# A change to a kernel

A Trainium2 kernel in raw Bass. Each change is traced through the code before it is run; then its result is given, and at the end why.

## The inputs

From the reference program:

~~~python
D_MODEL = 1024
BATCH = 1
SEQ = 512
DEPTH = 2
GRID_W = 64
CTX_LEN = 256
EPS = 1e-6
POOL_WINDOWS = (2, 4, 8, 16)
POOL_GROUPS = len(POOL_WINDOWS)
POOL_GROUP_DIM = D_MODEL // 8
POOL_WIDTH = POOL_GROUPS * POOL_GROUP_DIM
SGU_HEADS = 4
SGU_HEAD_DIM = D_MODEL // 8
SGU_WIDTH = SGU_HEADS * SGU_HEAD_DIM
CHUNK = 128
AB_IN = 2 * POOL_WIDTH + 3 * SGU_WIDTH
AB_MIX = POOL_WIDTH + SGU_WIDTH
FNET_HEADS = 4
FNET_HEAD_DIM = D_MODEL // 8
FNET_WIDTH = FNET_HEADS * FNET_HEAD_DIM
MLA_HEADS = 8
QK_NOPE = 64
QK_ROPE = 32
V_DIM = 64
Q_LORA = D_MODEL // 4
KV_LORA = D_MODEL // 8
MLA_WIDTH = MLA_HEADS * V_DIM
CD_IN = 2 * FNET_WIDTH + Q_LORA + KV_LORA + QK_ROPE + MLA_WIDTH
CD_MIX = FNET_WIDTH + MLA_WIDTH
ROPE_AXIS = QK_ROPE // 2
ROPE_BASE = 10000.0
Q_BLOCK = 128
ALPHA = (2 * DEPTH) ** 0.25
BETA = (8 * DEPTH) ** -0.25
N_EVEN = (DEPTH + 1) // 2
N_ODD = DEPTH // 2
CHUNK_2 = 64
HEAD_DIM = 64
N_HEADS_TOTAL = D_MODEL // HEAD_DIM
N_HEADS_B = N_HEADS_TOTAL // 4
def setup_inputs(seed=0):
    out = dict(first_inputs(seed))
    for name, value in second_inputs(seed + 1).items():
        if name != "x":
            out[name + "_2"] = value
    return out
def setup_inputs(seed=0):
    import zlib
    import numpy as np
    out = dict(_drawn_inputs(seed))
    spreads = {}
    factors = {'ctx': 8.0,
     'c_ctx': 5.279,
     'ab_b_mod': 8.0,
     'ab_pool_scale': 8.0,
     'ab_sgu_b': 8.0,
     'cd_b_mod': 8.0,
     'cd_q_norm': 8.0,
     'cd_kv_norm': 8.0,
     'cd_w_q_up': 6.632,
     'diff_lambda_k1_2': 8.0,
     'rel_bias_2': 2.681}
    for name, (base, spread) in spreads.items():
        noise = np.random.default_rng([zlib.crc32(name.encode()), seed]).standard_normal(out[name].shape)
        drawn = base * np.exp(spread * noise) if base else spread * noise
        out[name] = __import__('jax').numpy.asarray(drawn.astype(out[name].dtype))
    for name, factor in factors.items():
        out[name] = (out[name] * factor).astype(out[name].dtype)
    return out
~~~

## The kernel

This version passes the check below. Parts that the changes do not touch are left out, as marked.

~~~python
from contextlib import ExitStack
import math
import numpy as np
import concourse.bass as bass
from concourse import mybir
F32 = mybir.dt.float32
F32R = mybir.dt.float32r
ACT = mybir.ActivationFunctionType
ALU = mybir.AluOpType
AX = mybir.AxisListType
P = 128
D = 1024
# ... lines 13 to 16 left out
NT = L // P
NC = LC // P
BANK = 512
EPS = 1e-6
# ... lines 21 to 24 left out
FF = 2816
FT = FF // P
# ... lines 27 to 29 left out
NEG = -1e30
# ... lines 31 to 40 left out
NVEC = sum(k for _, k in VECS)
# ... lines 42 to 80 left out
    def __init__(self, sem, step=1):
        self.sem, self.step, self.count, self.values = sem, step, 0, {}
    def mark(self, event):
        self.count += self.step
        self.values[event] = self.count
        return self.sem, self.step
# ... lines 87 to 198 left out
def build(nc, A, out):
    ctx = ExitStack()
    names = [0]
    def sb(scope, name, shape, dt=F32):
        names[0] += 1
        return scope.enter_context(nc.sbuf_tensor(f"{name}_{names[0]}", shape, dt))
    with ctx:
        signals = []
        def signal(name, step=1):
            signals.append(Signal(ctx.enter_context(nc.semaphore(name)), step))
# ... lines 209 to 216 left out
        count_landed, post_g_landed = signal("inv_count_landed", 16), signal("post_g_landed", 16)
# ... lines 218 to 222 left out
        psum_full = signal("psum_full")
        w_hi_made, silu_c_made, mod_row_made = signal("w_hi_made"), signal("silu_c_made"), signal("mod_row_made")
        scaled_act, h_hi_made, ab_kept = signal("scaled_by_act"), signal("h_hi_made"), signal("ab_kept")
        gb_silu, gate_row_made, normed = signal("gb_silu_made"), signal("gate_row_made"), signal("normed")
        cd_kept, squared, f_cs_made = signal("cd_kept"), signal("squared"), signal("f_cs_made")
# ... lines 228 to 239 left out
        biased, residual, kept_dve = signal("variance_biased"), signal("residual_step"), signal("latent_kept_by_dve")
# ... lines 241 to 247 left out
        pool_biased = signal("mean_biased_by_pool")
        consts_set, zeroed, pooled = signal("consts_set"), signal("pool_in_zeroed"), signal("pooled")
        rsqrt_made, ln_made, masked = (signal(n) for n in ("rsqrt_made", "ln_made", "band_masked"))
        bank_of, freed = {}, {}
        psum = ctx.enter_context(nc.psum_tensor("psum", [P, 8 * BANK], F32))
        def bank(b, n=BANK, off=0):
            return psum[:, b * BANK + off:b * BANK + off + n]
        def full(event, n=BANK, off=0):
            return bank(bank_of.get(event, 0), n, off)
        def rows(event, p0, p1, n=BANK, off=0):
            b = bank_of.get(event, 0)
            return psum[p0:p1, b * BANK + off:b * BANK + off + n]
        raw = [sb(ctx, "raw", [P, 2048]) for _ in range(2)]
# ... lines 261 to 263 left out
        w_split = [(sb(ctx, "w_hi", [P, 2048], F32R), sb(ctx, "w_lo", [P, 2048], F32R)) for _ in range(2)]
        X = sb(ctx, "X", [P, NT, D])
# ... lines 266 to 270 left out
        main_plain = [sb(plain_scope, "h_plain", [P, KT, L]) for _ in range(2)][1]
        plain_scope.close()
        main_hi = sb(ctx, "h_hi", [P, KT, L], F32R)
        main_lo = sb(ctx, "h_lo", [P, KT, L], F32R)
        cols = sb(ctx, "cols", [P, NVEC])
# ... lines 276 to 281 stand in the diff
        work = [sb(ctx, "work", [P, BANK]) for _ in range(3)]
        stats = sb(ctx, "stats", [P, 32])
        ctx_parts = ExitStack()
        ctx_hi, ctx_lo = sb(ctx_parts, "ctx_hi", [P, KT, LC], F32R), sb(ctx_parts, "ctx_lo", [P, KT, LC], F32R)
        ctx_parts.close()
# ... lines 287 to 290 left out
        wide = [sb(ctx, "wide", [P, D]) for _ in range(2)]
        post_g, pre_g = sb(ctx, "post_g", [P, D]), sb(ctx, "pre_g", [P, D])
# ... lines 293 to 299 left out
        gate_rows = sb(first, "gate_rows", [P, 2, D])
        mod_row = [sb(first, "mod_row", [P, CW]) for _ in range(2)]
        ctx_scope, ab = ExitStack(), ExitStack()
        CTX = sb(ctx_scope, "CTX", [P, NC, D])
        x_turned = X[:, :, :].rearrange("p q (j n) -> p (q j) n", j=2)
# ... lines 305 to 317 left out
        v_norm = sb(ab, "v_norm", [P, 6, BANK])
# ... lines 319 to 328 left out
        cd = ExitStack()
# ... lines 330 to 464 left out
        def stat(kind, i, a, b):
            t, width, base, n = {"rms": (stats, 3, 0, 4), "turn": (stats, 3, 12, 4), "v": (stats_first, 9, 0, 24),
                                 "ln": (stats_first, 16, 0, 10), "latent": (stats_first, 2, 160, 10), "mla": (stats_first, 4, 180, 16),
                                 "band": (stats_mix, 3, 0, 24), "diff": (stats_mix, 7, 72, 16), "ob": (stats_mix, 8, 184, 4)}[kind]
            return t[:, base + width * (i % n) + a:base + width * (i % n) + b]
# ... lines 470 to 515 left out
        def sync_program(sp):
            loaded = [0]
            def raws_to(end):
                while loaded[0] < min(end + 1, len(PLAN)):
# ... lines 520 to 533 left out
                    if c > 1:
                        before = key_of[c - 2]
                        if before[0] == "mod":
                            sp.wait_ge(*psum_full["modp", before[1]])
                        else:
                            sp.wait_ge(*w_lo_made[before])
# ... lines 540 to 548 left out
            sp.dma_start(cols[:, :], A["l_columns"]).then_inc(*cols_landed.mark("all"))
            sp.dma_start(ident[:, :], A["k_ident"]).then_inc(*ident_landed.mark("all"))
            for p in range(4):
                for n in (p, p + 4):
                    sp.dma_start(mod_w[n][:, :, :], mod_chunk("ab_w_mod", n * CW)).then_inc(*mod_landed[n].mark(n))
                sp.dma_start(X[:, p, :], A["l_x_turned"][p]).then_inc(*x_landed[p].mark("turned"))
# ... lines 555 to 557 left out
            def plain_tokens():
                sp.wait_ge(*scaled_act["xs", 3, 0])
                sp.wait_ge(*part_made["sum", ("xs", 3, 1)])
                for t in range(NT):
                    sp.dma_start(X[:, t, :], A["x"][0, t * P:(t + 1) * P, :]).then_inc(*x_landed[t].mark("all"))
                sp.wait_ge(*scaled_act["xt", NT + 1, 0])
                sp.wait_ge(*part_made["sum", ("xt", NT + 1, 1)])
                sp.dma_start(CTX[:, :, :], A["ctx"][0].rearrange("(t p) d -> p t d", p=P)).then_inc(*ctx_landed.mark("all"))
            def late(m):
                s = m % 3 if m < 12 else 0
                before = m - 1 if m > 12 else m - 3
                sp.wait_ge(*psum_full["modp", 8 + before if m > 2 else 7])
# ... lines 570 to 632 left out
            def gains(s, layer):
                g = A["mix_post_g_2"] if s[0] == "mix" else A[f"ffn{s[1]}_post_g_2"]
                sp.dma_start(post_g[:, :], g[layer].partition_broadcast(P)).then_inc(*post_g_landed.mark(s))
# ... lines 636 to 642 left out
            before = None
            for layer in range(DEPTH):
                for s in (("ffn", 1, layer), ("mix", layer), ("ffn", 2, layer)):
                    begin = CHUNK["mix_in", layer, 0] if s[0] == "mix" else CHUNK["gate", s[1], layer, 0]
                    if s[0] == "ffn":
                        raws_to(begin + 4)
                        sp.wait_ge(*residual["scaled", before or "cd", NT - 1])
                        gains(s, layer)
                    if s[0] == "mix":
                        raws_to(begin + 3)
                        sp.wait_ge(*psum_full["y", before, NT - 1])
# ... lines 654 to 660 stand in the diff
                        for i, name in enumerate(("q1", "k1", "q2", "k2")):
                            sp.dma_start(lam[:, i, :], A[f"diff_lambda_{name}_2"][layer].partition_broadcast(P)).then_inc(*lam_landed.mark(layer))
                        raws_to(CHUNK[s, 3])
                        sp.wait_ge(*weighed["sum", s, 4 * NT - 1])
                        gains(s, layer)
                    before = s
            raws_to(len(PLAN))
            for t in range(NT):
                sp.wait_ge(*residual["x", before, t])
                sp.dma_start(out[0, t * P:(t + 1) * P, :], X[:, t, :]).then_inc(*stored.mark("all"))
            sp.wait_ge(*stored["all"])
        def tensor_program(pe):
            holder = {}
            rot = Ring(range(8))
            def claim(b, event):
                if b in holder:
                    pe.wait_ge(*freed.get(holder[b], (psum_full.sem, 1)))
# ... lines 678 to 729 left out
            def rms_turn(s, t):
                for h in range(2):
                    b = claim(2 * t + h, ("rt", s, t, h))
                    if h == 0:
                        pe.wait_ge(*residual["scaled", s, t])
# ... lines 735 to 750 left out
            def down(s, nk, hi, lo, ready, follow):
                chunks = nk // 2
                last = [chunks - TAIL + c for c in range(TAIL)]
                for c in range(chunks - TAIL):
                    begin((s, c))
                    for i in range(NT):
                        m = down_part(s, nk, hi, lo, c, i, i * P, ready, c == 0)
                    done(m, ("chunk", s, c))
                    end((s, c))
                for i in range(NT):
                    order = last if i or chunks == TAIL else [last[0], last[2], last[3], last[1]]
                    for n, c in enumerate(order):
                        if i == 0:
                            pe.wait_ge(*w_lo_made[s, c])
                        m = down_part(s, nk, hi, lo, c, i, i * P, ready, chunks == TAIL and n == 0)
                        if s == "cd" and i == n == 0:
                            attn_turns()
                        if n == TAIL - 1:
                            done(m, ("y", s, i))
                        elif i == NT - 1:
                            done(m, ("tail", s, c))
                        if i == NT - 1:
                            end((s, c))
                    if i and follow:
                        follow(i - 1)
                rot.at = 0
# ... lines 777 to 1338 left out
            before = "cd"
            for layer in range(DEPTH):
# ... lines 1341 to 1343 left out
                before = ("ffn", 2, layer)
        def scalar_program(act):
# ... lines 1346 to 1394 left out
            def turn(kind, t, hi, off, scale, shift):
# ... lines 1396 to 1400 left out
                for k in range(4):
                    m = act.activation(wv[:, k, :], src[:, k, :], ACT.Identity, scale=scale[:, k:k + 1], bias=shift[:, k:k + 1])
                    if k == 3:
                        m.then_inc(*scaled_act.mark(event))
                if kind != "xt":
                    freed[event] = scaled_act[event]
                act.wait_ge(*scaled_act[event])
                act.activation(tokens(hi, slice(0, 4), off, P), wv, ACT.Copy).then_inc(*h_hi_made.mark(event))
# ... lines 1409 to 1411 left out
                act.activation(tokens(hi, slice(4, 8), off, P), wv, ACT.Copy).then_inc(*h_hi_made.mark(event))
# ... lines 1413 to 1415 left out
            def gate_copy(event, s, h):
                copy(gate_rows[:, s, h * BANK:(h + 1) * BANK], event, full(event), gate_row_made)
            def normalize(s, t, tile):
                act.wait_ge(*residual["ln_bias", s, t])
                i = {"ab_x": 0, "ab_c": 4, "cd": 6}[s] + t
                act.activation(tile, tile, ACT.Identity, scale=stat("ln", i, 14, 15), bias=stat("ln", i, 15, 16)).then_inc(*normed.mark((s, t)))
            def turn_square(s, t):
                act.wait_ge(*(ln_put[t] if s == "cd" else residual["x", s, t]))
                if t:
                    act.wait_ge(*psum_full["rt", s, t - 1, 1])
                act.activation(wide[1][:, :], X[:, t, :], ACT.Square, scale=D ** -0.5,
                               accum_out=stat("turn", t, 0, 1)).then_inc(*squared.mark(("turn", s, t)))
            def turn_hi(s, t):
                for h in range(2):
                    event = ("rt", s, t, h)
                    act.wait_ge(*psum_full[event])
                    act.activation(main_hi[:, 4 * h:4 * h + 4, t * P:(t + 1) * P], full(event).rearrange("p (k n) -> p k n", k=4),
# ... lines 1433 to 1442 stand in the diff
                for c in range(chunks - TAIL):
                    if c:
                        split_at(first_chunk + c + 1)
                    if split_ff:
                        split_ff(c + 2)
                for n in range(1, TAIL):
                    if split_ff and n < 3:
                        split_ff(chunks - 3 + n)
                    if s != "cd":
                        split_at(first_chunk + chunks - TAIL + n)
                for i in range(NT):
                    if i == NT - 1 and s != "cd":
                        split_at(first_chunk + chunks)
                        split_at(first_chunk + chunks + 1)
                    if s != "cd":
                        sink(i)
                    if more and i:
                        turn_hi(s, i - 1)
                    if s == "cd" and i == NT - 2:
                        split_at(first_chunk + chunks)
                    if more and i < NT - 1:
                        turn_square(s, i)
                    if s == "cd" and i == NT - 2:
                        split_at(first_chunk + chunks + 1)
            def features(p):
# ... lines 1468 to 1472 left out
                act.activation(w[:, :], x_turned[:, k, :], ACT.Identity, scale=scale1[:, k, 0:1], bias=mod_ab[:, k, 0:1]).then_inc(*scaled_act.mark(event))
# ... lines 1474 to 1536 left out
            for ch in range(8):
# ... lines 1538 to 1541 left out
                if ch == 5:
                    for t in range(6):
                        w = work_tile(("latents", t))
                        act.wait_ge(*work_free(("latents", t)))
                        if t < NT:
                            event = ("q", t)
                            act.wait_ge(*psum_full[event])
                            act.activation(w[:, 0:LATENT_Q], full(event, 256), ACT.Square, accum_out=stat("latent", t, 0, 1)).then_inc(*squared.mark(event))
                        event = ("kv", t)
                        act.wait_ge(*psum_full[event])
                        act.activation(w[:, LATENT_Q:LATENT_Q + P], full(event, P, LATENT_Q), ACT.Square,
                                       accum_out=stat("latent", NT + t, 0, 1)).then_inc(*squared.mark(event))
# ... lines 1554 to 1614 left out
            for n in range(len(seq) + 2):
                if n in CD_PIECES:
                    split_piece(*CD_PIECES[n])
                if n < len(seq):
# ... lines 1619 to 1623 left out
                    act.activation(probs[n % 2][:, :], psum[:, b * BANK:b * BANK + LA], ACT.Exp, bias=stat("mla", n, 1, 2), scale=SC,
                                   accum_out=stat("mla", n, 2, 3)).then_inc(*exp_made.mark(("mla", hd, t)))
# ... lines 1626 to 1653 left out
            def ffn(f, layer, before, more):
                s = ("ffn", f, layer)
                used = []
                def gate(k, half_, n):
# ... lines 1658 to 1661 left out
                    elif before == "cd":
                        act.wait_ge(*residual[max((e for e in work_order if work_number[e] % 3 == u), key=work_number.get)])
# ... lines 1664 to 1678 left out
                def keep(q, product, to, name):
                    act.wait_ge(*psum_full["fast", s, q, product])
                    b = bank_of.get(("fast", s, q, to), 0)
                    act.activation(fast_stage(q, name), bank(b, quarter), ACT.Copy).then_inc(*fast_kept.mark((s, q, name)))
                def ff_rounded(c):
# ... lines 1684 to 1699 left out
                for q, key in enumerate(keys):
# ... lines 1701 to 1724 left out
                    if key[0] == "gate":
                        act.wait_ge(*psum_full["fast", s, q, 2])
                        act.activation(ff_plain[:, k, 0:quarter], full(("fast", s, q, "a"), quarter), ACT.Silu).then_inc(
                            *silu_made.mark(("fast", s, q, "first")))
                        freed["fast", s, q, "a"] = silu_made["fast", s, q, "first"]
                ff_rounded(0)
                ff_rounded(1)
                split_at(CHUNK[s, 1])
                if f == 1:
                    act.preload_act_table_set("natural_log_exp_and_others")
                down(s, FT, lambda i: residual_square(s, i), more, ff_rounded)
            def mixing(layer, before):
                s = ("mix", layer)
                def put(c0, half_, off, n):
                    dst, scale = feature[c0]
                    event = ("feature", s, c0, half_)
                    if type(scale) is list:
                        for part in range(2):
                            p0 = 64 * part
                            copy(dst[p0:p0 + 64, off:off + n], event, rows(event, p0, p0 + 64, n), mix_kept, (s, c0), scale=scale[part])
                    else:
                        copy(dst[:, off:off + n], event, full(event, n), mix_kept, (s, c0), scale=scale)
                sinks = [lambda half_, c0=c0: put(c0, half_, *HALVES[half_]) for c in range(2) for c0, _ in MIX_CHUNKS[c][1]]
                first_groups(before, sinks, CHUNK["mix_in", layer, 2])
                for step in MIX_ORDER["act"]:
# ... lines 1750 to 1765 left out
                    elif kind == "band_scores":
# ... lines 1767 to 1769 left out
                        act.activation(w, w, ACT.Exp, bias=stat("band", i, 0, 1), scale=-1.0, accum_out=stat("band", i, 1, 2)).then_inc(*exp_made.mark(("a", s, i)))
# ... lines 1771 to 1776 left out
                    elif kind == "diff_scores":
                        _, i, h, t = step
                        for mp in range(2):
                            w = (map1 if mp else map0)[i % 2][:, 0:(t + 1) * P]
                            act.wait_ge(*maxed["b", s, i, mp])
                            act.activation(w, w, ACT.Exp, bias=stat("diff", i, mp, mp + 1), scale=-1.0, accum_out=stat("diff", i, 2 + mp, 3 + mp)).then_inc(
# ... lines 1783 to 1845 left out
        def vector_program(dve):
# ... lines 1847 to 1877 left out
            def bias_variance(event, a, scale, weight=1.0):
                dve.tensor_scalar(a, a, scale / weight ** 2, EPS / weight ** 2, ALU.mult, ALU.add).then_inc(*biased.mark(event))
            dve.memset(silu_c[:, :, :], 0.0).then_inc(*silu_zeroed.mark("all"))
            def mod_turn(n):
# ... lines 1882 to 1892 left out
                dve.tensor_tensor(out_, out_, col(name, 2 * ch, 2).unsqueeze(2).broadcast_to([P, 2, 2]), ALU.add).then_inc(*mod_made.mark(n))
# ... lines 1894 to 1914 left out
            def layer_norm(s, t, tile, grow, g_row):
# ... lines 1916 to 1926 left out
                for h in range(2):
                    w, sl = work_tile(("lnw", s, t, h)), slice(h * BANK, (h + 1) * BANK)
                    dve.wait_ge(*work_free(("lnw", s, t, h)))
                    dve.tensor_tensor(w[:, :], y[:, sl], grow[:, sl], ALU.mult).then_inc(*residual.mark(("gated", s, t, h)))
                    freed["y", s, t, h] = residual["gated", s, t, h]
                    dve.wait_ge(*residual["gated", s, t, h])
                    dve.scalar_tensor_tensor(out=tile[:, sl], in0=tile[:, sl], scalar=ALPHA, in1=w[:, :], op0=ALU.mult,
                                             op1=ALU.add).then_inc(*residual.mark(("lnw", s, t, h)))
                dve.wait_ge(*residual["lnw", s, t, 1])
                for h in range(2):
                    m = dve.bn_stats(stat("ln", i, 6 * h, 6 * h + 6), tile[:, h * BANK:(h + 1) * BANK])
                m.then_inc(*residual.mark(("stats", s, t)))
                dve.wait_ge(*residual["stats", s, t])
                dve.bn_aggr(stat("ln", i, 12, 14), stat("ln", i, 0, 12)).then_inc(*residual.mark(("aggr", s, t)))
                dve.wait_ge(*residual["aggr", s, t])
                bias_variance(("ln", s, t), stat("ln", i, 13, 14), 1.0)
                if s == "cd":
# ... lines 1944 to 1946 left out
                    dve.scalar_tensor_tensor(out=tile, in0=tile, scalar=stat("ln", i, 12, 13), in1=g_row[:, :], op0=ALU.subtract,
                                             op1=ALU.mult).then_inc(*residual.mark(("gain", s, t)))
                    if t == NT - 1:
                        split_columns(("up", 1, 0, 0), 0)
                    dve.wait_ge(*residual["gain", s, t])
                    dve.wait_ge(*rsqrt_made["ln", s, t])
                    dve.scalar_tensor_tensor(out=tile, in0=tile, scalar=stat("ln", i, 14, 15), in1=cd_b[:, :], op0=ALU.mult,
# ... lines 1954 to 1957 left out
                dve.wait_ge(*rsqrt_made["ln", s, t])
                dve.scalar_tensor_tensor(out=stat("ln", i, 15, 16), in0=stat("ln", i, 12, 13), scalar=-1.0, in1=stat("ln", i, 14, 15),
                                         op0=ALU.mult, op1=ALU.mult).then_inc(*residual.mark(("ln_bias", s, t)))
            def turn_scale(s, t):
                if t == 0:
                    dve.wait_ge(*pre_g_landed[s])
                dve.wait_ge(*rsqrt_made["turn", s, t])
                dve.scalar_tensor_tensor(out=wide[1][:, :], in0=X[:, t, :], scalar=stat("turn", t, 2, 3), in1=pre_g[:, :], op0=ALU.mult,
                                         op1=ALU.mult).then_inc(*residual.mark(("scaled", s, t)))
            def turn_lo(s, t):
                for h in range(2):
                    event = ("rt", s, t, h)
                    ks, at = slice(4 * h, 4 * h + 4), slice(t * P, (t + 1) * P)
                    split_lo_of(event, main_lo[:, ks, at], full(event).rearrange("p (k n) -> p k n", k=4), main_hi[:, ks, at])
                    freed[event] = h_lo_made[event]
            def residual_add(s, t):
# ... lines 1974 to 1986 stand in the diff
                    if c:
                        split_at(first_chunk + c + 1)
                    if split_ff:
                        split_ff(c + 2)
                for n in range(1, TAIL):
                    if split_ff and n < 3:
                        split_ff(chunks - 3 + n)
                    if s != "cd":
                        split_at(first_chunk + chunks - TAIL + n)
                for i in range(NT):
                    if s == "cd":
                        sink(i)
                    if more and i:
                        turn_lo(s, i - 1)
                    if s != "cd":
                        sink(i)
                    elif i == NT - 2:
                        split_at(first_chunk + chunks)
                    if more and i < NT - 1:
                        turn_scale(s, i)
                    if i == NT - 2:
                        if s != "cd":
                            split_at(first_chunk + chunks)
                            split_at(first_chunk + chunks + 1)
# ... lines 2011 to 2033 left out
            def v_norms(t):
# ... lines 2035 to 2037 left out
                for i, ps in zip(heads, places):
                    m = dve.bn_stats(stat("v", i, 0, 6), ps)
# ... lines 2040 to 2046 left out
                dve.wait_ge(*rsqrt_made["v", t])
# ... lines 2048 to 2082 left out
            def mid_product(event):
# ... lines 2084 to 2093 left out
                dve.tensor_tensor(w.rearrange("p (q i) -> p q i", i=P), full(event, n).rearrange("p (q i) -> p q i", i=P),
                                  sgu_b[:, g, :].unsqueeze(1).broadcast_to([P, n // P, P]), ALU.add).then_inc(*part_made.mark(("biased", event)))
# ... lines 2096 to 2125 left out
            dve.tensor_tensor(shift_odd[:, :, :], shift_odd[:, :, :], mod_cd[:, 0:8, :], ALU.add).then_inc(*scale_made.mark("cd"))
# ... lines 2127 to 2137 left out
            def rms_latent(event, i, w, ps, scale):
                dve.wait_ge(*squared[event])
                bias_variance(event, stat("latent", i, 0, 1), scale)
                dve.wait_ge(*rsqrt_made[event])
# ... lines 2142 to 2164 left out
            def x_rows(t):
# ... lines 2166 to 2169 left out
                dve.tensor_tensor(X[:, t, :], X[:, t, :], ab_g[:, :], ALU.mult).then_inc(*ln_made.mark(("gain", t)))
                dve.wait_ge(*ln_made["gain", t])
                dve.tensor_tensor(X[:, t, :], X[:, t, :], ab_b[:, :], ALU.add).then_inc(*ln_made.mark(("ab_x", t)))
            for ch in range(8):
# ... lines 2174 to 2180 left out
                if ch == 5:
                    for t in range(6):
                        w = work_tile(("latents", t))
                        if t < NT:
                            event = ("q", t)
                            dve.wait_ge(*squared["kv", t])
# ... lines 2187 to 2249 left out
            for n in range(len(seq) + 2):
                if n < len(seq):
# ... lines 2252 to 2254 left out
                    dve.tensor_reduce(stat("mla", n, 0, 1), psum[:, b * BANK:b * BANK + LA], AX.X, ALU.max).then_inc(*maxed.mark(("raw", event)))
                    dve.wait_ge(*maxed["raw", event])
                    dve.tensor_scalar(stat("mla", n, 1, 2), stat("mla", n, 0, 1), -SC, None, ALU.mult).then_inc(*maxed.mark(("mla", *seq[n])))
# ... lines 2258 to 2261 left out
                if 0 <= n - 1 < len(seq):
# ... lines 2263 to 2267 left out
                    dve.tensor_copy(probsT[(n - 1) % 2][:, BANK:LA], full(event, LA - BANK)).then_inc(*turned_dve.mark(("mla", hd, t)))
                    freed[event] = turned_dve["mla", hd, t]
                    dve.reciprocal(stat("mla", n - 1, 3, 4), stat("mla", n - 1, 2, 3)).then_inc(*summed.mark(("mla", hd, t)))
# ... lines 2271 to 2304 left out
            def ffn(f, layer, before, more):
# ... lines 2306 to 2315 left out
                def mix_tokens():
# ... lines 2317 to 2320 left out
                    dve.wait_ge(*h_lo_made["rt", before, NT - 1, 1])
# ... lines 2322 to 2369 left out
                def first_block(q):
                    dve.wait_ge(*psum_full["fast", s, q, 3])
                    dve.wait_ge(*fast_summed[s, q, "half", "5"])
                    dve.tensor_tensor(places(q)[0], fast_stage(q, "6"), full(("fast", s, q, "c"), quarter), ALU.add).then_inc(*fast_summed.mark((s, q, "12")))
                    freed["fast", s, q, "c"] = fast_summed[s, q, "12"]
                def last_blocks(q):
# ... lines 2376 to 2391 left out
                    if not gates:
# ... lines 2393 to 2395 left out
                        dve.tensor_tensor(rest, rest, wide[q % 2][:, quarter:], ALU.mult).then_inc(*fast_summed.mark((s, q, "end")))
                def ff_rest(c):
# ... lines 2398 to 2401 left out
                first_groups(before, sinks, CHUNK["gate", f, layer, 1], mix_tokens)
# ... lines 2403 to 2430 left out
                    if following:
                        for name in ("S1", "S2", "S3", "S4"):
                            lo_mixed(following, name)
                    first_block(q)
                ff_rest(0)
                last_blocks(len(keys) - 1)
                ff_rest(1)
                split_at(CHUNK[s, 1])
                down(s, FT, lambda i: residual_add(s, i), more, ff_rest)
            def mixing(layer, before):
                s = ("mix", layer)
                lam_init = 0.8 - 0.6 * math.exp(-0.3 * layer)
                first_groups(before, [lambda half_: None] * 4, CHUNK["mix_in", layer, 2])
                def lambda_sums():
                    dve.wait_ge(*lam_landed[layer])
                    for i in range(2):
                        dve.tensor_tensor(lam[:, 2 * i, :], lam[:, 2 * i, :], lam[:, 2 * i + 1, :], ALU.mult).then_inc(*lam_made.mark((s, i)))
                        dve.wait_ge(*lam_made[s, i])
                        dve.tensor_reduce(lam_s[:, i:i + 1], lam[:, 2 * i, :], AX.X, ALU.add).then_inc(*lam_made.mark(("sums", s)))
# ... lines 2450 to 2455 left out
                for step in MIX_ORDER["dve"]:
# ... lines 2457 to 2465 left out
                    elif kind == "band_scores":
# ... lines 2467 to 2479 left out
                        if width > near:
                            dve.tensor_scalar(w[:, 0:width - near], full(event, width - near), far[:, h:h + 1], None, ALU.add, ALU.min,
                                              accum_out=lowest).then_inc(*biased_in.mark(("far", event)))
                            dve.wait_ge(*biased_in["far", event])
                        dve.tensor_tensor_reduce(out=w[:, width - near:width], in0=full(event, near, width - near), in1=band_bias[:, h, 256 - near:256],
                                                 scale=1.0, scalar=lowest if width > near else -NEG, op0=ALU.add, op1=ALU.min,
                                                 accum_out=lowest).then_inc(*maxed.mark(("a", s, i)))
                        freed[event] = maxed["a", s, i]
                    elif kind == "band_value_pair":
# ... lines 2489 to 2495 left out
                        dve.tensor_tensor(o_tok[:, t, h * 64:(h + 2) * 64].rearrange("p (n c) -> p n c", n=2), full(event, P).rearrange("p (n c) -> p n c", n=2),
                                          pair_stats("band", i, 2).unsqueeze(2).broadcast_to([P, 2, 64]), ALU.mult).then_inc(*attn_put.mark(("a", s, i + 1)))
                        freed[event] = attn_put["a", s, i + 1]
                    elif kind == "diff_scores":
                        _, i, h, t = step
                        width = (t + 1) * P
                        for mp in range(2):
# ... lines 2503 to 2511 left out
                            dve.tensor_tensor_reduce(out=w, in0=dist[:, L - width:L], in1=full(event, width), scale=slope_of(h), scalar=-NEG, op0=ALU.add,
                                                     op1=ALU.min, accum_out=stat("diff", i, mp, mp + 1)).then_inc(*maxed.mark(("b", s, i, mp)))
                            freed[event] = maxed["b", s, i, mp]
                    elif kind == "diff_weights":
# ... lines 2516 to 2521 left out
                        dve.reciprocal(stat("diff", i, 4, 6), stat("diff", i, 2, 4)).then_inc(*summed.mark(("b", s, i)))
# ... lines 2523 to 2528 left out
                    elif kind == "diff_value_pair":
# ... lines 2530 to 2532 left out
                        dve.tensor_tensor(o_tok[:, t, 384 + h * 64:384 + (h + 2) * 64].rearrange("p (n c) -> p n c", n=2), full(event, P).rearrange("p (n c) -> p n c", n=2),
                                          pair_stats("diff", i, 4).unsqueeze(2).broadcast_to([P, 2, 64]), ALU.mult).then_inc(*attn_put.mark(("b", s, i + 1)))
# ... lines 2535 to 2584 left out
                    elif kind == "assemble_gain":
                        t = step[1]
                        ov = o_tok[:, t, 384:640].rearrange("p (h c) -> p h c", h=4)
                        dve.wait_ge(*rsqrt_made["ob", s, t])
                        dve.tensor_tensor(ov, ov, stat("ob", t, 4, 8).unsqueeze(2).broadcast_to([P, 4, 64]), ALU.mult).then_inc(*ob_step.mark(("normed", s, t)))
                        dve.wait_ge(*ob_step["normed", s, t])
                        dve.tensor_tensor(ov, ov, sub_g[:, :].unsqueeze(1).broadcast_to([P, 4, 64]), ALU.mult).then_inc(*ob_step.mark(("done", s, t)))
# ... lines 2592 to 2607 left out
        def gpsimd_program(pool):
            def rsqrt(event, o, a, n):
                pool.wait_ge(*biased[event])
                pool.tensor_tensor(o, a, half[:, 0:n], ALU.pow).then_inc(*rsqrt_made.mark(event))
            pool.memset(ones[:, :], 1.0).then_inc(*consts_set.mark("ones"))
            pool.memset(half[:, :], -0.5).then_inc(*consts_set.mark("half"))
            pool.wait_ge(*consts_set["half"])
# ... lines 2615 to 2635 left out
            def ln_deviation(s, t):
                i = {"ab_x": 0, "ab_c": 4, "cd": 6}[s] + t
                rsqrt(("ln", s, t), stat("ln", i, 14, 15), stat("ln", i, 13, 14), 1)
# ... lines 2639 to 2643 left out
            for t in range(6):
                for kind in ("q", "kv") if t < NT else ("kv",):
                    i = t + NT * (kind == "kv")
                    rsqrt((kind, t), stat("latent", i, 1, 2), stat("latent", i, 0, 1), 1)
            pool.wait_ge(*psum_full["kv", 5])
            pool.wait_ge(*rsqrt_made["kv", 5])
            for i in range(1, 4):
                if i > 1:
                    pool.wait_ge(*slots_zeroed["key", i - 1])
                pool.memset(kT[i][32 * ZERO_AT[i]:32 * ZERO_AT[i] + 32, :], 0.0).then_inc(*slots_zeroed.mark(("key", i)))
            pool.wait_ge(*psum_full["spec", 3])
            for i in range(1, 4):
                pool.wait_ge(*slots_zeroed[("query", i - 1) if i > 1 else ("key", 3)])
                pool.memset(qT[i][32 * ZERO_AT[i]:32 * ZERO_AT[i] + 32, :], 0.0).then_inc(*slots_zeroed.mark(("query", i)))
            pool.wait_ge(*slots_zeroed["query", 3])
            def mean_rsqrt(event, kind, t, weight=1.0):
                pool.wait_ge(*squared[event])
                pool.tensor_scalar(stat(kind, t, 1, 2), stat(kind, t, 0, 1), 1.0 / weight ** 2, EPS / weight ** 2, ALU.mult,
                                   ALU.add).then_inc(*pool_biased.mark(event))
                pool.wait_ge(*pool_biased[event])
                pool.tensor_tensor(stat(kind, t, 2, 3), stat(kind, t, 1, 2), half[:, 0:1], ALU.pow).then_inc(*rsqrt_made.mark(event))
            for t in range(NT):
                if t:
                    mean_rsqrt(("turn", "cd", t - 1), "turn", t - 1)
                ln_deviation("cd", t)
            for layer in range(DEPTH):
                for s in (("ffn", 1, layer), ("mix", layer), ("ffn", 2, layer)):
                    before = {"mix": ("ffn", 1, layer)}.get(s[0])
                    if s[0] == "ffn":
                        before = ("mix", layer) if s[1] == 2 else ("cd" if layer == 0 else ("ffn", 2, layer - 1))
                    mean_rsqrt(("turn", before, 3), "turn", 3)
                    if s[0] == "mix":
# ... lines 2676 to 2680 left out
                        for step in MIX_ORDER["pool"]:
                            if step[0] == "assemble_norm":
                                t = step[1]
                                rsqrt(("ob", s, t), stat("ob", t, 4, 8), stat("ob", t, 0, 4), 4)
                            elif step[0] == "out_end":
                                mean_rsqrt(("y", s, step[1]), "rms", step[1])
                            elif step[0] == "square":
                                mean_rsqrt(("turn", s, step[1]), "turn", step[1])
                    last = s == ("ffn", 2, DEPTH - 1)
                    if s[0] == "ffn":
                        for t in range(NT):
                            if t and not last:
                                mean_rsqrt(("turn", s, t - 1), "turn", t - 1)
                            mean_rsqrt(("y", s, t), "rms", t, 0.5)
        for program in (sync_program, tensor_program, scalar_program, vector_program, gpsimd_program):
            program(Tally())
        for s in signals:
            s.count = 0
        block = ctx.enter_context(nc.Block())
        block.sync(sync_program)
        block.tensor(tensor_program)
# ... lines 2702 to 2762 left out
~~~

## The check

Each version is built for the chip and then run in the instruction-level simulator with its race detector on. The run must end, and the outputs must be finite and agree with the reference within bounds. A version can fail by a data race, a semaphore race, a deadlock, NaN or inf, wrong values, a read of memory that it has not written, or a refusal by the build. The simulator fills memory that was never written with NaN and refuses most reads of bytes that still belong to an earlier tile. The race detector takes semaphore waits and drains, with what follows from them, as order. Queue order serves between TensorE's matmuls and transposes, except in the row-tile case below; on another engine it does not order a compute instruction's write after an earlier compute instruction's read, whatever the distance. It also counts as data races, when nothing orders them, two engines on one PSUM bank and 32-partition quadrant, reads included; two matmuls from different row tiles of one tiling mode into one bank and quadrant; and two Pool instructions in which different Q7 cores both read or both write the same 16 partitions, the cores being counted from each operand's start partition. A wait on an engine's compute instruction covers its earlier compute instructions. Most reads of SBUF or PSUM bytes last written under another tensor's name are refused, padding included.

## Change 1, to the kernel above

~~~diff
--- before.py
+++ after.py
@@ -276,6 +276,7 @@
         ident = sb(ctx, "ident", [P, P])
         ones = sb(ctx, "ones", [P, P])
         half = sb(ctx, "minus_half", [P, 8])
+        unused = sb(ctx, "squares_unused", [P, 8])
         rounded_scope = ExitStack()
         work_rounded = [sb(rounded_scope, "work_rounded", [P, BANK], F32R) for _ in range(2)]
         rounded_scope.close()
@@ -654,7 +655,7 @@
                         sp.dma_start(band_bias[:, :, :], A["l_band_bias"][layer].rearrange("h q k -> q h k")).then_inc(*band_landed.mark(layer))
                         sp.dma_start(far[:, :], A["l_far_bias"][layer].partition_broadcast(P)).then_inc(*band_landed.mark(layer))
                         sp.dma_start(strict[:, :], A["k_strict"]).then_inc(*stick_landed.mark(layer))
-                        sp.wait_ge(*residual["normed", before, NT - 1])
+                        sp.wait_ge(*residual["gained", before, NT - 1])
                         sp.dma_start(dist, A["k_distance"]).then_inc(*dist_landed.mark(layer))
                         raws_to(begin + 4)
                         sp.dma_start(sub_g[:, :], A["diff_subln_g_2"][layer].partition_broadcast(P)).then_inc(*lam_landed.mark(layer))
@@ -1433,10 +1434,8 @@
                                    ACT.Copy).then_inc(*h_hi_made.mark(event))
             def residual_square(s, t):
                 event = ("y", s, t)
-                if t:
-                    act.wait_ge(*residual["x", s, t - 1])
                 act.wait_ge(*psum_full[event])
-                act.activation(wide[0][:, :], psum[:, 2 * t * BANK:(2 * t + 2) * BANK], ACT.Square, scale=D ** -0.5,
+                act.activation(unused[:, 0:1].broadcast_to([P, D]), psum[:, 2 * t * BANK:(2 * t + 2) * BANK], ACT.Square, scale=D ** -0.5,
                                accum_out=stat("rms", t, 0, 1)).then_inc(*squared.mark(event))
             def down(s, nk, sink, more=True, split_ff=None):
                 first_chunk, chunks = CHUNK[s, 0], nk // 2
@@ -1974,13 +1973,16 @@
                 event, y, w = ("y", s, t), psum[:, 2 * t * BANK:(2 * t + 2) * BANK], wide[0]
                 if t == 0:
                     dve.wait_ge(*post_g_landed[s])
+                else:
+                    dve.wait_ge(*residual["x", s, t - 1])
+                dve.wait_ge(*psum_full[event])
+                dve.tensor_tensor(w[:, :], y, post_g[:, :], ALU.mult).then_inc(*residual.mark(("gained", s, t)))
+                dve.wait_ge(*residual["gained", s, t])
                 dve.wait_ge(*rsqrt_made[event])
-                dve.scalar_tensor_tensor(out=w[:, :], in0=y, scalar=stat("rms", t, 2, 3), in1=post_g[:, :], op0=ALU.mult,
-                                         op1=ALU.mult).then_inc(*residual.mark(("normed", s, t)))
+                dve.scalar_tensor_tensor(out=X[:, t, :], in0=w[:, :], scalar=stat("rms", t, 2, 3), in1=X[:, t, :], op0=ALU.mult,
+                                         op1=ALU.add).then_inc(*residual.mark(("x", s, t)))
                 for h in range(2):
-                    freed["y", s, t, h] = residual["normed", s, t]
-                dve.wait_ge(*residual["normed", s, t])
-                dve.tensor_tensor(X[:, t, :], X[:, t, :], w[:, :], ALU.add).then_inc(*residual.mark(("x", s, t)))
+                    freed["y", s, t, h] = residual["x", s, t]
             def down(s, nk, sink, more=True, split_ff=None):
                 first_chunk, chunks = CHUNK[s, 0], nk // 2
                 for c in range(chunks - TAIL):
~~~

### Trace

1. The hunks, in order.
- Hunk 1 adds `unused`, an fp32 `[P, 8]` SBUF tile of 32 bytes per partition before padding, between `half` and the `work_rounded` scope.
- Hunk 2 makes the `dist` load wait on `residual["gained", before, NT - 1]` in place of `"normed"`.
- Hunk 3 drops the ACT wait on `residual["x", s, t - 1]` and sends the Square's main output to `unused[:, 0:1].broadcast_to([P, D])`. The source is still banks 2t and 2t+1, and the accumulator is still `stat("rms", t, 0, 1)`.
- Hunk 4 rebuilds the DVE `residual_add`. It multiplies `y` by `post_g` into `wide[0]` first (`gained`), then waits for the rsqrt, then does one `scalar_tensor_tensor` into X. `freed["y", ...]` becomes the `x` mark.

2. Allocation. `unused` comes before both `work_rounded` and `work`, so those two overlays still start at the same address, and later tiles shift together. Growth is tens of bytes, so no sum is formed. Only ACT writes `unused`, and no printed line reads it, so unwritten bytes are not read through it.

3. Operand legality. The Square reads PSUM and writes fp32 SBUF on ACT, at step 0 over 1024 elements. The Trainium skill does not say whether a zero-step output is refused for an engine instruction; its warning on repeated destinations concerns DMA. `gained` has one PSUM input (`y`) and one SBUF input, within the PSUM page's limit of one PSUM tensor input for VectorE. The last operation has `w` and X in SBUF, both starting at partition 0, so they share a quadrant. Writing X in place reads and writes the same elements.

4. Signal counts. Before, each t marked `residual` twice (`normed`, `x`). Now it marks it twice as well (`gained`, `x`). Values are rebuilt by the Tally pass, so thresholds follow. The printed waits on `"normed"` for these events were changed or removed in hunks 2 and 4. Left-out lines could hold another and are not guessed at.

5. Can the `dist` load overwrite something still being read? The line defining `dist` is left out. Its placement fits `post_g`: mix gains are loaded only after `weighed["sum", s, 4 * NT - 1]`. If so, the last reader of `post_g` in the preceding ffn is now `gained` for t = 3, and the wait names that very instruction. On that reading the new wait does the old one's work.

6. Reuse of `wide[0]`. For t = 1, 2 and 3 `gained` rewrites `wide[0]` after `dve.wait_ge(*residual["x", s, t - 1])`, whose instruction was the last reader. At t = 0 in an ffn, `last_blocks` reads `wide[q % 2]` on DVE. The down product needs the results of that block, so `psum_full["y", s, 0]` follows those reads. ACT no longer writes `wide[0]` in `residual_square`, so the dropped ACT wait is not needed for that buffer.

7. Does the dropped wait matter for `unused`? With `more` true, ACT runs sink(i), then `turn_square(s, i)`, which waits on `residual["x", s, i]`. That mark follows `rsqrt_made`, which follows `squared`, so for i = 0, 1 and 2 the next Square comes after the earlier one completed. In the last ffn, Pool's `not last` suggests no turns. Consecutive Squares then overwrite `unused` with no printed wait between them that covers the earlier one. Whether the detector reports that same-engine write after write is not settled by the stated rules.

8. Who else reads the y banks? Formerly DVE's first read of `y` came after `dve.wait_ge(*rsqrt_made[event])`. Pool makes that mark after `pool.wait_ge(*squared[event])`, so ACT's read had finished. Now the first read is `dve.tensor_tensor(w[:, :], y, post_g[:, :], ALU.mult)`, before the rsqrt wait. ACT's Square waits on `psum_full[event]` alone, and so does this read, apart from `post_g` or `x`. Both cover banks 2t and 2t+1 on all four quadrants. The PSUM page of the Trainium skill states that ScalarE and VectorE reads of one bank and quadrant collide, reads against reads included. Does some other wait order them?

9. A middle trip, i = 1 of an ffn with `more`. ACT issues sink(1), then turn_hi(0). DVE issues turn_lo(0), which calls `split_lo_of` on `main_hi`, and then sink(1). The body of `split_lo_of` is left out, but it needs the values marked by `h_hi_made["rt", s, 0, h]`. A wait on that covers ACT's earlier instructions, Square 1 among them. So t = 1, 2 and 3 can be ordered by this route.

10. The first trip, i = 0. No turn_lo exists, because `if more and i` is false. DVE goes from the tail splits and `split_ff` straight to sink(0). ACT's split work for those same chunks comes before its sink(0), so waits on that work cannot cover Square 0. In `residual_add(s, 0)` the waits ahead of the read are `post_g_landed[s]` and `psum_full["y", s, 0]`. The first is a DMA released in ffn1 of layer 0 by `residual["scaled", "cd", 3]`, from before the down phase. The second is a TensorE mark that needs no Square. Nothing puts Square 0 before `gained`.

11. The other direction: does ACT's Square 0 wait for `gained` 0? Its printed waits contain only `psum_full["y", s, 0]`. ACT first waits on `residual["x", s, 0]` in `turn_square(0)`, after Square 0. So banks 0 and 1 are read by ACT and DVE with neither ordered, both released by the same TensorE mark.

12. The same in other places. In the last ffn without turns, t = 1, 2 and 3 lose the cover of step 9 too. For t = 1, `x` 0 needs `squared` 0, not `squared` 1. The mix order depends on left-out lists.

13. Deadlock check. `gained` waits on TensorE, on the DMA, or on an earlier DVE mark. The final operation waits on Pool, which waits on ACT's Square, and that waits on TensorE. Freeing y at `x` is later but closes no cycle on the printed lines. Values come out as y·g·r + X, the same product reassociated.

14. Weighing. The zero-step output and the repeated write of `unused` are possible objections. The unordered ACT and DVE reads of banks 0 and 1 at t = 0 of the first ffn hold on every schedule, and the check counts them as a race. The forecast is a data race there.

Verdict before the run: it fails with a data race (chance of passing: 6 in 100).

### Result

The version was refused by the build.

~~~text
AssertionError: Activation output 0 (squares_unused_23): the access pattern [[8, 128], [0, 1024]] ([step, count] pairs, steps in elements) names some elements more than once. No semaphore wait can go between two writes of one instruction, and bass does not define which of them stays (an accumulating DMA loses additions). Name each element once, or split the instruction into several, each waiting for the one before to complete.
  line 1734, in ffn: down(s, FT, lambda i: residual_square(s, i), more, ff_rounded)
  line 1457, in down: sink(i)
  line 1734, in <lambda>: down(s, FT, lambda i: residual_square(s, i), more, ff_rounded)
  line 1438, in residual_square: act.activation(unused[:, 0:1].broadcast_to([P, D]), psum[:, 2 * t * BANK:(2 * t + 2) * BANK], ACT.Square, scale=D ** -0.5,
~~~

## Trying a fix

The build refuses the Square in `residual_square`. Its output, `unused[:, 0:1].broadcast_to([P, D])`, has pattern `[[8, 128], [0, 1024]]`: row step 8 over 128 partitions, then step 0 over 1024 elements, so each partition's one element is named 1024 times. Hunk 3's output line set this off; step 3 left its legality open. Kept as one instruction, the Square needs 1024 distinct elements. `wide[0]` has them without new space, but `residual_add` reads it at t - 1, so the ACT wait on `residual["x", s, t - 1]` must return. `gained` overwrites `wide[0]` and reads the same PSUM banks, so it must follow the Square: waiting on `squared[event]` orders both and cures the race of steps 8 to 12. The gain product still precedes the rsqrt wait.

~~~diff
--- before.py
+++ after.py
@@ -277,5 +277,4 @@
         ones = sb(ctx, "ones", [P, P])
         half = sb(ctx, "minus_half", [P, 8])
-        unused = sb(ctx, "squares_unused", [P, 8])
         rounded_scope = ExitStack()
         work_rounded = [sb(rounded_scope, "work_rounded", [P, BANK], F32R) for _ in range(2)]
@@ -1435,6 +1434,8 @@
             def residual_square(s, t):
                 event = ("y", s, t)
+                if t:
+                    act.wait_ge(*residual["x", s, t - 1])
                 act.wait_ge(*psum_full[event])
-                act.activation(unused[:, 0:1].broadcast_to([P, D]), psum[:, 2 * t * BANK:(2 * t + 2) * BANK], ACT.Square, scale=D ** -0.5,
+                act.activation(wide[0][:, :], psum[:, 2 * t * BANK:(2 * t + 2) * BANK], ACT.Square, scale=D ** -0.5,
                                accum_out=stat("rms", t, 0, 1)).then_inc(*squared.mark(event))
             def down(s, nk, sink, more=True, split_ff=None):
@@ -1976,5 +1977,5 @@
                 else:
                     dve.wait_ge(*residual["x", s, t - 1])
-                dve.wait_ge(*psum_full[event])
+                dve.wait_ge(*squared[event])
                 dve.tensor_tensor(w[:, :], y, post_g[:, :], ALU.mult).then_inc(*residual.mark(("gained", s, t)))
                 dve.wait_ge(*residual["gained", s, t])
~~~

Every Square element now has its own place, and allocation returns to the passing layout. `squared[event]` follows ACT's wait on `psum_full[event]`, so it orders the matmuls, the Square's PSUM read and its write of `wide[0]` before `gained`. Square t follows `x` t - 1, the last reader of `wide[0]`. Both marks per t remain, and no printed wait closes a cycle. The main risk is a left-out waiter on the removed `"normed"` mark, or a left-out use of `dist`; a pass is likely. Chance of passing: 88 in 100.

The patched version passed the check.

The pass confirms that a full-width output builds and that the patched order holds in the check; it was not run on a chip. The patch cures the fault. It restores the ACT wait that the change had dropped and gives up the separate scratch tile and the overlap of `gained` with the Square, but keeps the gain product ahead of the rsqrt wait and the single scale-and-add. The pass does not test the new `squared[event]` wait alone.

## Why change 1 failed

The deciding rule is the builder's, given in its message: an instruction's output may name each element once, because no semaphore wait can go between two writes of one instruction. That nothing reads the result is no exemption. Before the change, the Square wrote the full width of `wide[0]`, and its wait on `residual["x", s, t - 1]` protected that buffer's last reader.

On a chip. The build refuses this version, so no program exists and nothing reaches a chip.

The trace in hindsight. Step 3 saw the step of 0 "over 1024 elements" but left its legality open, and step 14 kept it as a possible objection while forecasting a data race. That is the wrong kind of failure: the build comes before any simulated race. The DMA page of the Trainium skill gives the same reason for a DMA: no semaphore wait can go between two writes of one DMA. Asking whether that reason stops at DMA would have put the refusal first.

Steps 8, 10 and 11 describe a second fault: at t = 0 the Square and `gained` read banks 0 and 1 with no printed order. The build stopped before any run could show it.

Step 7 asked about writes to `unused` between Squares and missed the repetition inside one.

To carry over. When a change sends an unwanted main output to a broadcast tile, count how often one instruction's output names each element; this builder refuses an output that names an element more than once, as a step of 0 with a count above 1 does, even where no printed line reads the result.
